# A change to a kernel

A Trainium2 kernel in Tile. Each change is traced through the code before it is run; then its result is given, and at the end why.

## The inputs

From the reference program:

~~~python
D_MODEL = 1024
BATCH = 1
SEQ = 512
DEPTH = 2
PLE_DIM = 256
HEAD_DIM = 64
N_Q_HEADS = 16
N_KV_HEADS = 4
Q_PER_KV = N_Q_HEADS // N_KV_HEADS
WINDOW = 128
BLOCK = 128
ROPE_THETA = 10000.0
ATT_Q = N_Q_HEADS * HEAD_DIM
ATT_KV = N_KV_HEADS * HEAD_DIM
RW_HEADS = 16
RW_HEAD = 64
RW_DIM = RW_HEADS * RW_HEAD
DECAY_RANK = 64
ICLR_RANK = 64
GATE_RANK = 160
RW_SHIFT_COLS = 3 * RW_DIM + DECAY_RANK + ICLR_RANK + GATE_RANK
D_IN = ATT_Q + 2 * ATT_KV + RW_SHIFT_COLS + 2 * D_MODEL
FFN_DIM = 2816
CONV_W = 3
NORM_EPS = 1e-6
GN_EPS = 64e-5
POOL_WINDOWS = (2, 4, 8, 16)
N_POOL_GROUPS = len(POOL_WINDOWS)
POOL_GROUP_DIM = D_MODEL // 8
POOL_DIM = N_POOL_GROUPS * POOL_GROUP_DIM
N_HEADS = D_MODEL // 128
QK_NOPE = 64
QK_ROPE = 32
V_DIM = 64
Q_LORA = 384
KV_LORA = 256
ATTN_DIM = N_HEADS * V_DIM
Q_BLOCK = 128
D_FF = 4 * D_MODEL
N_MOD = 6
EPS = 1e-6
IN_SPLITS = (POOL_DIM, Q_LORA, KV_LORA, QK_ROPE, D_MODEL, D_MODEL)
D_IN_2 = sum(IN_SPLITS)
def setup_inputs(seed=0):
    out = dict(first_inputs(seed))
    for name, value in second_inputs(seed + 1).items():
        if name != "x":
            out[name + "_2"] = value
    return out
def setup_inputs(seed=0):
    import zlib
    import numpy as np
    out = dict(_drawn_inputs(seed))
    spreads = {}
    factors = {'att_sinks': 4.512,
     'rw_gn_b': 5.179,
     'conv_b': 4.865,
     'ln1_g_2': 8.0,
     'ln2_g_2': 8.0,
     'b_ada_2': 6.409,
     'q_norm_g_2': 8.0,
     'w_uq_2': 5.505,
     'kv_norm_g_2': 8.0,
     'w_uk_2': 6.332,
     'pool_scale_2': 8.0,
     'final_g_2': 2.828}
    for name, (base, spread) in spreads.items():
        noise = np.random.default_rng([zlib.crc32(name.encode()), seed]).standard_normal(out[name].shape)
        drawn = base * np.exp(spread * noise) if base else spread * noise
        out[name] = __import__('jax').numpy.asarray(drawn.astype(out[name].dtype))
    for name, factor in factors.items():
        out[name] = (out[name] * factor).astype(out[name].dtype)
    return out
~~~

## The kernel

This version passes the check below. Parts that the changes do not touch are left out, as marked.

~~~python
import math
from contextlib import ExitStack, contextmanager
import numpy as np
import concourse.bass as bass
import concourse.tile as tile
from concourse import mybir
F32 = mybir.dt.float32
F32R = mybir.dt.float32r
I32 = mybir.dt.int32
AF = mybir.ActivationFunctionType
ALU = mybir.AluOpType
PSUM = bass.MemoryType.PSUM
S = 512
D = 1024
# ... lines 15 to 21 stand in the diff
DEC = math.exp(-0.5)
def _cols_of(n):
    return (n + 127) // 128
class Packed:
    def __init__(self):
        self.at = {}
        self.n = 0
    def add(self, name, ncols):
        self.at[name] = (self.n, ncols)
# ... lines 31 to 37 left out
def param_layout():
    pk = Packed()
    for l in range(2):
        for nm, n in (
            ("norm_mix_pre", 8), ("rw_mu", 27), ("rw_w0", 8), ("rw_a0", 8), ("rw_k_k", 8),
            ("rw_k_a", 8), ("rw_r_k", 8), ("rw_gn_w", 8), ("rw_gn_b", 8), ("norm_mix_post", 8),
            ("norm_ffn_pre", 8), ("conv_w", 3 * 2 * NFF), ("conv_b", 2 * NFF),
            ("norm_ffn_post", 8), ("norm_ple", 8), ("att_sinks", 16),
        ):
            pk.add((nm, l), n)
    for l in range(2):
        for nm, n in (
            ("ln1_g_2", 8), ("ln2_g_2", 8), ("b_ada_2", 48), ("q_norm_g_2", 3),
            ("kv_norm_g_2", 2), ("pool_scale_2", 4),
        ):
            pk.add((nm, l), n)
# ... lines 54 to 56 left out
PARAMS = param_layout()
def host_params(inp):
    out = np.zeros((128, PARAMS.n), np.float32)
    for (nm, l), (c0, n) in PARAMS.at.items():
# ... lines 61 to 77 left out
    for nm, n in (
        ("ident", 128), ("bd", 128), ("bdm", 128), ("maska", 128), ("band", 256), ("reset", 512), ("ones", 1), ("ind2", 2), ("indt", 256), ("rec", 64),
        ("rope", 6),
    ):
# ... lines 82 to 84 left out
def host_consts():
# ... lines 86 to 91 left out
    bd = (i[:, None] // 64 == i[None, :] // 64).astype(np.float32)
# ... lines 93 to 127 left out
OFF_K, OFF_V, OFF_RW = 1024, 1280, 1536
OFF_GA, OFF_GB = OFF_RW + 3360, OFF_RW + 3360 + 1024
ROWS = [np.arange(128 * k, 128 * k + 128) for k in range(32)]
def tile_cols(off, j):
    return np.arange(128) + off + 128 * j
class Kern:
    def __init__(self, ctx, tc, stream, params, consts, xt, pt, pos, pos2, w_ada, rwa, out):
# ... lines 135 to 140 left out
        self.raw = {}
# ... lines 142 to 144 left out
        self.cp = self.pool("cp", 1)
        self.wp = self.pool("wp", 1)
        self.hp = self.pool("hp", 1)
    def pool(self, name, bufs, ctx=None, **kw):
        return (ctx or self.ctx).enter_context(
            self.tc.tile_pool(name=name, bufs=bufs, reuse_waits="tile", **kw))
    def t(self, pool, shape, tag, bufs, dt=F32):
        self.n_id += 1
        return pool.tile(list(shape), dt, name=f"{tag}_{self.n_id}", tag=tag, bufs=bufs)
    def ps(self, tag="mm", shape=(128, 512)):
        return self.t(self.pp, shape, tag, self.banks[tag])
    @contextmanager
    def phase(self, name, nw, **banks):
        with ExitStack() as ctx:
            self.nw, self.banks = nw, banks
            self.pp = self.pool(self.name(name + "p"), 1, ctx, space=PSUM)
            yield self.pool(self.name(name), 1, ctx)
# ... lines 162 to 168 stand in the diff
        if g in self.grp or g * GRP // SLAB >= self.stream.shape[0]:
            return
        s = g * GRP // SLAB
        self._slab(s)
        o = (g * GRP % SLAB) * 128
        raw = self.raw[s][:, o:o + GRP * 128]
        hi = self.t(self.wp, [128, GRP * 128], "whi", 5, F32R)
        lo = self.t(self.wp, [128, GRP * 128], "wlo", 5, F32R)
        self.nc.scalar.copy(out=hi, in_=raw)
        eng = self.nc.gpsimd if g % 3 == 2 else self.nc.vector
        eng.tensor_tensor(out=lo, in0=raw, in1=hi, op=ALU.subtract)
        self.grp[g] = (hi, lo)
        if (g + 1) * GRP % SLAB == 0:
            del self.raw[s]
            self.raw[s] = None
    def unit(self, key, l, rows, cols):
        u = len(self.units)
        self.units.append((key, l, rows, cols))
        g = u // GRP
# ... lines 188 to 194 stand in the diff
        return hi, lo, o
    def align(self, n):
        while len(self.units) % n:
            self.unit(None, 0, None, None)
    def mm(self, ps, key, l, cols, xs, rows=None, k0=0, kn=None, first=True, last=True):
        kn = len(xs) if kn is None else kn
        m = len(cols)
        for k in range(k0, k0 + kn):
            rk = ROWS[k] if rows is None else rows[k]
            hi, lo, o = self.unit(key, l, rk, cols)
            K = len(rk)
            xh, xl = xs[k]
            st = first and k == k0
            sp = last and k == k0 + kn - 1
            self.three(ps, hi[:K, o:o + m], lo[:K, o:o + m], xh, xl, st, sp)
    def three(self, ps, ah, al, bh, bl, start, stop):
        mm = self.nc.tensor.matmul
        mm(ps, lhsT=ah, rhs=bh, start=start, stop=False)
        mm(ps, lhsT=ah, rhs=bl, start=False, stop=False)
        mm(ps, lhsT=al, rhs=bh, start=False, stop=stop)
    def par(self, nm, l, j=0, n=1):
        c0, _ = PARAMS.at[nm, l]
        return self.prm[:, c0 + j:c0 + j + n]
    def con(self, nm, j=0, n=None):
        c0, w = CONSTS.at[nm]
        return self.cst[:, c0 + j:c0 + (w if n is None else j + n)]
    def setup(self):
# ... lines 222 to 231 left out
    def trig(self, pool, dst, pos_ap, freq, turn, phase, sign):
# ... lines 233 to 247 left out
        c3 = 2 * math.pi - c1 - c2
# ... lines 249 to 255 left out
    def split(self, src, hi, lo, scale=None):
# ... lines 257 to 263 left out
    def hl(self, pool, tag, bufs, shape=(128, S)):
# ... lines 265 to 270 left out
    def add_sq(self, acc, a, pool):
# ... lines 272 to 276 left out
        sq = self.w(pool)
# ... lines 278 to 282 left out
        p = self.ps("ax")
# ... lines 284 to 292 left out
        p = self.ps("ax")
# ... lines 294 to 297 left out
    def rstd_b(self, acc, pool, scale, eps, tag="rb", bufs=1):
        r = self.rstd(acc, pool, scale, eps)
        p = self.bcast(r)
        rb = self.t(pool, [128, S], tag, bufs)
        self.nc.scalar.copy(out=rb, in_=p)
# ... lines 303 to 307 left out
    def take(self, x, gcol):
        hi, lo = self.hl(self.hp, "h", KT)
        self.split(x, hi, lo, scale=gcol)
        return hi, lo
    def post(self, ys, acc, pool, scale, gcol, p_take=None):
        nc = self.nc
        _, rb = self.rstd_b(acc, pool, scale, 1e-6)
# ... lines 315 to 326 left out
    def derive(self, l):
        nc = self.nc
        dv = self.t(self.cp, [128, 67], "dv", 1)
        nc.vector.tensor_scalar(out=dv[:, 0:27], in0=self.par("rw_mu", l, 0, 27), scalar1=-1.0, scalar2=1.0,
                                op0=ALU.mult, op1=ALU.add)
        for o, nm in ((27, "rw_w0"), (35, "rw_a0"), (43, "rw_k_a"), (59, "norm_ple")):
            nc.vector.tensor_scalar(out=dv[:, o:o + 8], in0=self.par(nm, l, 0, 8), scalar1=0.5, scalar2=None,
                                    op0=ALU.mult)
        nc.vector.tensor_scalar(out=dv[:, 51:59], in0=self.par("rw_k_a", l, 0, 8), scalar1=-0.5, scalar2=1.0,
                                op0=ALU.mult, op1=ALU.add)
        self.dv = dv
    def w(self, pool, cols=S, tag="w", bufs=None):
        t = self.t(pool, [128, 528], tag, self.nw if bufs is None else bufs)
        return t[:, :cols]
    def gate(self, ps, pool, rb=None):
        nc = self.nc
        u = self.w(pool)
        src = ps
        if rb is not None:
            nc.vector.tensor_tensor(out=u, in0=ps, in1=rb, op=ALU.mult)
            src = u
        nc.scalar.activation(out=u, in_=src, func=AF.Tanh, scale=0.5)
        return u
    def dram(self, n, nm):
        return self.tc.dram_tile([n, 128, S], F32, name=self.name(nm))
    def hybrid(self, l, xs, acc, last):
        nc = self.nc
        self.derive(l)
        m1 = self.dram(KT, "m1")
        gb = self.dram(KT, "gb")
        ry = self.dram(KT, "ry")
        with self.phase("att", 6, mm=4, ax=4) as p:
            rs, rb0 = self.rstd_b(acc, p, 1.0 / D, 1e-6)
            rb = self.t(self.hp, [128, S], "rb", 1)
            nc.gpsimd.tensor_copy(out=rb, in_=rb0)
            os = self.attention(l, xs, rs, rb, p)
            for j in range(KT):
                ps = self.ps()
                self.mm(ps, "w_in", l, tile_cols(OFF_GA, j), xs)
                th = self.gate(ps, p, rb)
                ps = self.ps()
# ... lines 368 to 379 stand in the diff
                u = self.w(p)
                nc.sync.dma_start(out=u, in_=ry[j])
                hl = self.hl(p, "ry", KT)
                self.split(u, *hl)
                rs_.append(hl)
            ms = []
            for j in range(KT):
                g, m = self.w(p), self.w(p)
                nc.sync.dma_start(out=g, in_=gb[j])
# ... lines 389 to 394 left out
                self.split(m, *hl, scale=0.5)
                ms.append(hl)
            xs, acc = self.out_post(l, "w_out", ms, p, 1.0 / D, lambda k: self.par("norm_mix_post", l, k),
                                    lambda k: self.par("norm_ffn_pre", l, k))
        with self.phase("ffn", 5, mm=4, ax=4) as p:
            _, rb = self.rstd_b(acc, p, 1.0 / D, 1e-6)
            hid = []
            for j in range(NFF):
                cs = []
                for a in range(2):
                    f = a * NFF + j
                    ps = self.ps()
                    self.mm(ps, "w_up", l, tile_cols(0, f), xs)
                    u = self.w(p, S + 2)
                    nc.gpsimd.memset(u[:, :2], 0.0)
                    nc.vector.tensor_tensor(out=u[:, 2:], in0=ps, in1=rb, op=ALU.mult)
                    c = self.w(p)
                    tap = lambda i: self.par("conv_w", l, 2 * NFF * i + f)
                    nc.scalar.activation(out=c, in_=u[:, 2:], func=AF.Identity, scale=tap(2), bias=self.par("conv_b", l, f))
# ... lines 414 to 421 left out
            xs, acc = self.out_post(l, "w_down", hid, p, 1.0 / D, lambda k: self.par("norm_ffn_post", l, k), None)
        with self.phase("ple", 14, mm=4, ax=4) as p:
# ... lines 424 to 445 left out
            half = lambda k: self.dv[:, 59 + k:60 + k]
# ... lines 447 to 450 left out
    def out_post(self, l, key, ops, pool, scale, gcol, nxt):
        ys, acc = [], None
# ... lines 453 to 459 left out
        return self.post(ys, acc, pool, scale, gcol, p_take=nxt or (lambda k: None))
    def attention(self, l, xs, rs, rb, pool):
# ... lines 462 to 477 left out
        for p in range(2):
            ps = self.ps()
            self.mm(ps, "w_in", l, tile_cols(OFF_K, p), xs)
            h, lo = self.hl(pool, "kk", 2)
# ... lines 482 to 490 left out
            h0, l0, o = self.unit("w_in", l, ROWS[k], tile_cols(OFF_V, 0))
            self.unit("w_in", l, ROWS[k], tile_cols(OFF_V, 1))
# ... lines 493 to 509 left out
        for p in range(2):
            qs = []
            for i in range(4):
                ps = self.ps()
                self.mm(ps, "w_in", l, QORD[4 * p + i], xs)
                h, lo = self.hl(pool, "q", 4)
                rope(ps, h, lo)
                qs.append((h, lo))
            for n in range(4):
# ... lines 519 to 521 left out
                for e in range(2):
                    r0 = 64 * e
                    h0 = 4 * (2 * p + e)
                    sc = [self.ps("ax") for _ in range(2)]
# ... lines 526 to 538 left out
                    nm = self.t(pool, [128, 4], "nm", 3)
                    nc.vector.scalar_tensor_tensor(out=nm, in0=mx, scalar=0.125, in1=sink, op0=ALU.mult, op1=ALU.max)
                    es = self.t(pool, [128, 4], "es", 3)
                    nc.vector.tensor_tensor(out=es, in0=sink, in1=nm, op=ALU.subtract)
                    nc.vector.tensor_scalar(out=nm, in0=nm, scalar1=-1.0, scalar2=None, op0=ALU.mult)
                    nc.scalar.activation(out=es, in_=es, func=AF.Exp)
                    pr = self.t(pool, [128, 4, 256], "pr", 2)
                    sm = self.t(pool, [128, 4], "sm", 3)
                    for i in range(4):
                        nc.scalar.activation(out=pr[:, i, :w], in_=s3[i // 2][:, i % 2, :w], func=AF.Exp, scale=0.125,
                                             bias=nm[:, i:i + 1], accum_out=sm[:, i:i + 1])
# ... lines 550 to 553 left out
                    for kb in range(nk):
                        tp = self.ps("ax")
                        for i in range(4):
                            nc.tensor.transpose(tp[:, 128 * i:128 * i + 128], pr[:, i, 128 * kb:128 * kb + 128], self.con("ident"))
                        pts[e, kb] = self.hl(pool, "pt", 4)
                        self.split(tp, *pts[e, kb])
                o = self.ps("mm")
                st = True
                for e in range(2):
                    for kb in range(nk):
                        b = (n - 1 + kb) if n else 0
                        self.three(o, vh[:, b, p, 64 * e:64 * e + 128], vl[:, b, p, 64 * e:64 * e + 128],
                                   *pts[e, kb], st, e == 1 and kb == nk - 1)
                        st = False
# ... lines 568 to 570 left out
    def shift_mix(self, ps, rb, l, j, pool, out, m=128):
        nc = self.nc
        z = self.w(pool)
        mu, nmu = self.par("rw_mu", l, j), self.dv[:, j:j + 1]
        nc.vector.tensor_tensor(out=z[:m], in0=ps[:m], in1=rb[:m], op=ALU.mult)
# ... lines 576 to 585 stand in the diff
        nc.sync.dma_start(out=g2[:, 0], in_=self.rwa[l, 1])
        nc.sync.dma_start(out=g2[:32, 1], in_=self.rwa[l, 2, :32])
        lr = self.t(pool, [128, S], "lr", 1)
        gd = self.t(pool, [128, 2, S], "gd", 1)
        for j, dst, m in ((0, lr, 128), (1, gd[:, 0], 128), (2, gd[:, 1], 32)):
            ps = self.ps()
            self.mm(ps[:m], "w_in", l, OFF_RW + MU_TILES[j], xs)
            self.shift_mix(ps, rb, l, j, pool, dst, m)
        nc.scalar.activation(out=lr[:64], in_=lr[:64], func=AF.Tanh)
# ... lines 595 to 726 stand in the diff
        for b in range(4):
            nc.tensor.matmul(ps[:, 2 * b:2 * b + 2], lhsT=sq[:, 128 * b:128 * b + 128], rhs=self.con("ind2"), start=True, stop=True)
        q = self.t(pool, [128, 8], "hq", 2)
        if affine is None:
            nc.vector.tensor_scalar(out=q, in0=ps[:, :8], scalar1=1e-24, scalar2=None, op0=ALU.max)
        else:
            nc.vector.tensor_scalar(out=q, in0=ps[:, :8], scalar1=affine[0], scalar2=affine[1], op0=ALU.mult, op1=ALU.add)
        rr = self.t(pool, [128, 8], "hr", 2)
        nc.gpsimd.tensor_tensor(out=rr, in0=q, in1=self.nh[:, :8], op=ALU.pow)
        ps = self.ps("ax")
        for b in range(4):
            nc.tensor.transpose(ps[:2, 128 * b:128 * b + 128], rr[:, 2 * b:2 * b + 2], self.con("ident"))
        hi = self.t(pool, [2, S], "hrh", 1, F32R)
        lo = self.t(pool, [2, S], "hrl", 1, F32R)
        self.split(ps[:2], hi, lo)
        ps = self.ps("ax")
# ... lines 743 to 783 stand in the diff
    def ada(self, l, pool):
        nc = self.nc
        if self.silu is None:
            c = self.par("c_2", 0, 0, 8)
            self.silu = self.t(self.cp, [128, 8], "silu", 1)
            nc.scalar.activation(out=self.silu, in_=c, func=AF.Tanh, scale=0.5)
# ... lines 790 to 792 left out
        ps = self.ps("ax")
        for cb in range(6):
            acc = self.t(pool, [128, 1024], "ada", 2)
# ... lines 796 to 803 left out
            for f in range(8):
                nc.tensor.matmul(ps[:, 8 * cb + f:8 * cb + f + 1], lhsT=acc[:, 128 * f:128 * f + 128],
                                 rhs=self.con("ones"), start=True, stop=True)
        nc.vector.tensor_tensor(out=mod, in0=ps[:, :48], in1=self.par("b_ada_2", l, 0, 48), op=ALU.add)
        for a, nm in ((1, "ln1_g_2"), (4, "ln2_g_2")):
            m = mod[:, 8 * a:8 * a + 8]
            nc.vector.scalar_tensor_tensor(out=m, in0=m, scalar=1.0, in1=self.par(nm, l, 0, 8), op0=ALU.add, op1=ALU.mult)
        self.mods[l] = mod
    def norm2(self, xt, acc, pool, l, a):
        nc = self.nc
        _, rb = self.rstd_b(acc, pool, 1.0 / D, 1e-6)
        mod = self.mods[l]
        xs = []
        for k in range(KT):
# ... lines 818 to 820 left out
            hi, lo = self.hl(self.hp, "h", KT)
# ... lines 822 to 831 left out
    def pool_mixer(self, l, xs, pool):
        nc = self.nc
        out = []
        for g, w in enumerate((2, 4, 8, 16)):
# ... lines 836 to 850 left out
            dh = self.hl(pool, "pd", 2)
# ... lines 852 to 858 left out
    def mla(self, l, xs, pool):
        nc = self.nc
        mm = nc.tensor.matmul
# ... lines 862 to 872 left out
        _, rq = self.rstd_b(acc, pool, 1.0 / 384, 1e-6, tag="rq")
# ... lines 874 to 878 left out
        ps = self.ps()
# ... lines 880 to 887 left out
        for j in range(4):
# ... lines 889 to 894 left out
                pv = [self.ps("ax") for _ in range(4)]
# ... lines 896 to 913 left out
            hs, pts = [], []
            for e in range(2):
# ... lines 916 to 936 left out
                for n in range(4):
                    w = 128 * (n + 1)
                    wm = max(w, 256)
                    sc = self.ps("ax")
# ... lines 941 to 943 left out
                    nm = self.t(pool, [128, 1], "nm", 3)
# ... lines 945 to 951 left out
                    tp = self.ps("ax")
                    for b in range(n + 1):
                        nc.tensor.transpose(tp[:, 128 * b:128 * b + 128], pr[:, 128 * b:128 * b + 128], self.con("ident"))
# ... lines 955 to 968 left out
    def second(self, l, xs, last):
# ... lines 970 to 972 left out
        with self.phase("pl", 14, mm=4, ax=4) as p:
            ys = self.pool_mixer(l, xs, p)
# ... lines 975 to 982 left out
        with self.phase("mla", 8, mm=4, ax=4) as p:
            os = self.mla(l, xs, p)
            ms = []
# ... lines 986 to 996 left out
        with self.phase("out", 8, mm=4, ax=4) as p:
# ... lines 998 to 1013 left out
            xs = self.norm2(xt, acc, p, l, 1)
        with self.phase("ff", 6, mm=4, ax=4) as p:
# ... lines 1016 to 1033 left out
            if last:
                _, rb = self.rstd_b(acc, p, 1.0 / D, 1e-6)
# ... lines 1036 to 1044 left out
    def run(self):
        self.silu, self.mods = None, {}
        self.setup()
        with self.phase("in", 10, mm=4, ax=4) as p:
# ... lines 1049 to 1056 left out
            xs, acc = [], None
# ... lines 1058 to 1061 left out
        for l in range(2):
            got = self.hybrid(l, xs, acc, l == 1)
            xs, acc = got if l == 0 else (got, None)
        for l in range(2):
            xs = self.second(l, xs, l == 1)
def host_stream(units, inp, n_slab):
    out = np.zeros((n_slab, 128, SLAB, 128), np.float32)
    cache = {}
    for u, (key, l, rows, cols) in enumerate(units):
        if key is None:
            continue
        if (key, l) not in cache:
            a = np.asarray(inp[key])[l]
            cache[key, l] = a.reshape(-1, 128) if key == "w_pool_2" else a.reshape(a.shape[0], -1)
        out[u // SLAB, :len(rows), u % SLAB, :len(cols)] = cache[key, l][np.ix_(rows, cols)]
    return out.reshape(n_slab, 128, SLAB * 128)
# ... lines 1078 to 1085 left out
def host_inputs(inp):
    f = lambda a: np.ascontiguousarray(a)
    return {
        "params": host_params(inp),
        "consts": host_consts(),
        "xt": f(np.asarray(inp["x"])[0].T).reshape(KT, 128, S),
        "pt": f(np.asarray(inp["p"])[:, 0].transpose(0, 2, 1)).reshape(2, 2, 128, S),
        "pos": f(np.asarray(inp["positions"])[0]),
        "pos2": f(np.asarray(inp["positions_2"])[0]),
# ... lines 1095 to 1101 stand in the diff
    from concourse.bass_utils import run_bass_kernel_spmd as _run
    arrays = host_inputs(inputs)
    nc = _bacc.Bacc("TRN2", target_bir_lowering=False, num_devices=1)
    ap = {k: nc.dram_tensor(k, a.shape, mybir.dt.from_np(a.dtype), kind="ExternalInput").ap() for k, a in arrays.items()}
    stream = nc.dram_tensor("stream", (N_SLAB, 128, SLAB * 128), F32, kind="ExternalInput").ap()
    out = nc.dram_tensor("out", (KT, 128, S), F32, kind="ExternalOutput").ap()
    with _tile.TileContext(nc) as tc, ExitStack() as ctx:
        k = Kern(ctx, tc, stream, ap["params"], ap["consts"], ap["xt"], ap["pt"], ap["pos"], ap["pos2"],
                 ap["w_ada"], ap["rwa"], out)
        k.run()
# ... lines 1112 to 1114 stand in the diff
~~~

## The check

Each version is built for the chip and then run in the instruction-level simulator with its race detector on. The run must end, and the outputs must be finite and agree with the reference within bounds. A version can fail by a data race, a semaphore race, a deadlock, NaN or inf, wrong values, a read of memory that it has not written, or a refusal by the build. The simulator fills memory that was never written with NaN and refuses most reads of bytes that still belong to an earlier tile. Tile gives a tile its slot at its first write; tiles of one tag take their slots in the order in which the code first writes them, while other ready work may be reordered; a deadlock over slots is found when the kernel is built.

## Change 1, to the kernel above

~~~diff
--- before.py
+++ after.py
@@ -15,7 +15,7 @@
 KT = D // 128
 NEG = -1.0e30
 GRP = 4
-SLAB = 16
+SLAB = 8
 HD = 64
 C = 64
 NCH = S // C
@@ -162,7 +162,7 @@
     def _slab(self, s):
         if s in self.raw or s >= self.stream.shape[0]:
             return
-        r = self.t(self.wp, [128, SLAB * 128], "raw", 2)
+        r = self.t(self.wp, [128, SLAB * 128], "raw", 3)
         self.nc.sync.dma_start(out=r, in_=self.stream[s])
         self.raw[s] = r
     def _group(self, g):
@@ -188,7 +188,7 @@
         if u % GRP == 0:
             for a in range(3):
                 self._group(g + a)
-            self._slab((g + 3) * GRP // SLAB)
+            self._slab((g + 4) * GRP // SLAB)
             self.grp.pop(g - 1, None)
         hi, lo = self.grp[g]
         o = (u % GRP) * 128
@@ -368,12 +368,21 @@
                 self.mm(ps, "w_o_att", l, ROWS[j], os, rows=QORD)
                 nc.vector.scalar_tensor_tensor(out=th, in0=th, scalar=1.0, in1=ps, op0=ALU.add, op1=ALU.mult)
                 nc.sync.dma_start(out=m1[j], in_=th)
-        with self.phase("rw", 11, mm=3, ax=2, sq=2, y=1) as p:
-            self.rwkv(l, xs, rb, p, ry)
-            for j in range(KT):
-                ps = self.ps()
-                self.mm(ps, "w_in", l, tile_cols(OFF_GB, j), xs)
-                nc.sync.dma_start(out=gb[j], in_=self.gate(ps, p, rb))
+        with self.phase("lr", 8, mm=4, ax=4) as p:
+            low = self.rwkv_rank(l, xs, rb, p)
+        with self.phase("rw", 12, mm=3, ax=2, sq=2, y=1) as p:
+            def gate_b(j):
+                def go():
+                    ps = self.ps()
+                    self.mm(ps, "w_in", l, tile_cols(OFF_GB, j), xs)
+                    nc.sync.dma_start(out=gb[j], in_=self.gate(ps, p, rb))
+                return go
+            self.n_s = 0
+            self.sts = []
+            for i in range(3):
+                self.sts.append(self.t(p, [128, 2, 128], "s", 3))
+                nc.gpsimd.memset(self.sts[i], 0.0)
+            self.rwkv(l, xs, rb, p, low, ry, [gate_b(j) for j in range(KT)])
         with self.phase("mix", 14, mm=4, ax=4) as p:
             rs_ = []
             for j in range(KT):
@@ -576,10 +585,9 @@
         nc.scalar.activation(out=out[:m], in_=z[:m], func=AF.Copy, scale=nmu[:m])
         nc.vector.scalar_tensor_tensor(out=out[:m, 1:S], in0=z[:m, 0:S - 1], scalar=mu[:m], in1=out[:m, 1:S],
                                        op0=ALU.mult, op1=ALU.add)
-    def rwkv(self, l, xs, rb, pool, ry):
+    def rwkv_rank(self, l, xs, rb, pool):
         nc = self.nc
         mm = nc.tensor.matmul
-        ident = self.con("ident")
         wa = self.t(pool, [128, 1024], "wa", 1)
         nc.sync.dma_start(out=wa, in_=self.rwa[l, 0])
         g2 = self.t(pool, [128, 2, 1024], "g2", 1)
@@ -595,132 +603,278 @@
         for a, m in ((0, 128), (1, 32)):
             nc.scalar.activation(out=gd[:m, a], in_=gd[:m, a], func=AF.Tanh, scale=0.5)
             nc.gpsimd.tensor_scalar(out=gd[:m, a], in0=gd[:m, a], scalar1=0.5, scalar2=0.5, op0=ALU.mult, op1=ALU.add)
+        ud, td, gg = self.dram(8, "ud"), self.dram(8, "td"), self.dram(8, "gg")
+        dv = self.dv
         for j in range(8):
-            r, k = self.w(pool), self.w(pool)
-            v = self.t(pool, [128, 64 + S], "v", 2)
-            nc.gpsimd.memset(v[:, :64], 0.0)
-            for a, dst in ((0, r), (1, k), (2, v[:, 64:])):
+            jc = slice(128 * j, 128 * j + 128)
+            ps = self.ps("ax")
+            mm(ps, lhsT=wa[:64, jc], rhs=lr[:64], start=True, stop=True)
+            u = self.w(pool)
+            nc.scalar.activation(out=u, in_=ps, func=AF.Tanh, scale=0.5, bias=dv[:, 27 + j:28 + j])
+            nc.gpsimd.tensor_scalar(out=u, in0=u, scalar1=1.0, scalar2=None, op0=ALU.add)
+            nc.sync.dma_start(out=ud[j], in_=u)
+            ps = self.ps("ax")
+            mm(ps, lhsT=wa[64:, jc], rhs=lr[64:], start=True, stop=True)
+            u = self.w(pool)
+            nc.scalar.activation(out=u, in_=ps, func=AF.Tanh, scale=0.5, bias=dv[:, 35 + j:36 + j])
+            nc.sync.dma_start(out=td[j], in_=u)
+            ps = self.ps("ax")
+            mm(ps, lhsT=g2[:, 0, jc], rhs=gd[:, 0], start=True, stop=False)
+            mm(ps, lhsT=g2[:32, 1, jc], rhs=gd[:32, 1], start=False, stop=True)
+            u = self.w(pool)
+            nc.scalar.copy(out=u, in_=ps)
+            nc.sync.dma_start(out=gg[j], in_=u)
+        return ud, td, gg
+    def weave(self, *lists):
+        todo = [(i + 0.5) / len(x) for x in lists for i in range(len(x))]
+        who = [(k, i) for k, x in enumerate(lists) for i in range(len(x))]
+        for _, (k, i) in sorted(zip(todo, who)):
+            lists[k][i]()
+    def rwkv(self, l, xs, rb, pool, low, ry, fill):
+        sts = [dict(q=q) for q in range(4)]
+        pj = [self.rw_proj(l, xs, rb, pool, st) for st in sts]
+        nf = len(fill) // 4
+        self.weave(pj[0])
+        self.weave(self.rw_prep(l, pool, low, sts[0]), pj[1])
+        for q in range(4):
+            st = sts[q]
+            nxt = self.rw_prep(l, pool, low, sts[q + 1]) if q < 3 else []
+            self.weave(self.rw_inv(pool, st), pj[q + 1] if 0 < q < 3 else [], fill[nf * q:nf * q + nf])
+            self.weave(self.rw_seq(pool, st), nxt)
+            self.weave(self.rw_gn(l, pool, low, st, ry))
+    def rw_proj(self, l, xs, rb, pool, st):
+        nc = self.nc
+        def one(e, a, nm):
+            def go():
+                j = 2 * st["q"] + e
+                if nm == "v":
+                    v = self.t(pool, [128, 64 + S], "v", 4)
+                    nc.gpsimd.memset(v[:, :64], 0.0)
+                    st[nm, e], dst = v, v[:, 64:]
+                else:
+                    st[nm, e] = dst = self.w(pool)
                 ps = self.ps()
                 self.mm(ps, "w_in", l, tile_cols(OFF_RW + 1024 * a, j), xs)
                 self.shift_mix(ps, rb, l, 3 + 8 * a + j, pool, dst)
-            self.rwkv_heads(l, j, r, k, v, wa, g2, lr, gd, pool, ry)
-    def rwkv_heads(self, l, j, r, k, v, wa, g2, lr, gd, pool, ry):
+            return go
+        return [one(e, a, nm) for e in range(2) for a, nm in ((1, "k"), (0, "r"), (2, "v"))]
+    def rw_prep(self, l, pool, low, st):
+        nc = self.nc
+        mm = nc.tensor.matmul
+        ud, td, gg = low
+        dv = self.dv
+        c3 = lambda a: a.rearrange("p (c t) -> p c t", c=NCH)
+        out = []
+        for e in range(2):
+            j = 2 * st["q"] + e
+            pa = lambda nm, j=j: self.par(nm, l, j)
+            def decay(e=e, j=j):
+                u = self.w(pool)
+                nc.sync.dma_start(out=u, in_=ud[j])
+                L = self.w(pool)
+                nc.vector.tensor_tensor_scan(out=L, data0=self.con("reset"), data1=u, initial=0.0, op0=ALU.mult, op1=ALU.add)
+                P = self.t(pool, [128, NCH, C + 1], "P", 2)
+                nc.gpsimd.memset(P[:, :, 0:1], 1.0)
+                nc.scalar.activation(out=P[:, :, 1:], in_=c3(L), func=AF.Exp, scale=-0.5 * DEC)
+                nc.scalar.activation(out=L, in_=L, func=AF.Exp, scale=0.5 * DEC)
+                if e == 0:
+                    st["pc"] = self.t(pool, [128, 2, NCH], "pc", 2)
+                nc.gpsimd.tensor_copy(out=st["pc"][:, e], in_=P[:, :, C])
+                st["P", e], st["Pi", e] = P, L
+            def norm(e=e, pa=pa):
+                k = st["k", e]
+                sq = self.w(pool)
+                nc.scalar.activation(out=sq, in_=k, func=AF.Square, scale=pa("rw_k_k"))
+                R = self.head_rsqrt(sq, pool, None)
+                kn = self.w(pool)
+                nc.vector.scalar_tensor_tensor(out=kn, in0=k, scalar=pa("rw_k_k"), in1=R, op0=ALU.mult, op1=ALU.mult)
+                st["kn", e] = kn
+            def ab(e=e, j=j, pa=pa):
+                k, r, kn, P, Pi = (st[x, e] for x in ("k", "r", "kn", "P", "Pi"))
+                st["AR", e] = AR = self.t(pool, [128, NCH, 2, C], "AR", 4)
+                st["BK", e] = BK = self.t(pool, [128, NCH, 2, C], "BK", 3)
+                ti = self.w(pool)
+                nc.sync.dma_start(out=ti, in_=td[j])
+                nc.vector.scalar_tensor_tensor(out=AR[:, :, 0], in0=c3(kn), scalar=-0.5, in1=P[:, :, 0:C], op0=ALU.mult, op1=ALU.mult)
+                nc.gpsimd.tensor_tensor(out=kn, in0=kn, in1=Pi, op=ALU.mult)
+                nc.vector.scalar_tensor_tensor(out=BK[:, :, 0], in0=c3(ti), scalar=1.0, in1=c3(kn), op0=ALU.add, op1=ALU.mult)
+                nc.scalar.activation(out=ti, in_=ti, func=AF.Identity, scale=dv[:, 43 + j:44 + j], bias=dv[:, 51 + j:52 + j])
+                nc.vector.tensor_tensor(out=k, in0=k, in1=ti, op=ALU.mult)
+                nc.vector.tensor_tensor(out=BK[:, :, 1], in0=c3(k), in1=c3(Pi), op=ALU.mult)
+                nc.gpsimd.tensor_tensor(out=AR[:, :, 1], in0=c3(r), in1=P[:, :, 1:], op=ALU.mult)
+            def tri(half, e=e):
+                def go():
+                    AR, BK = st["AR", e], st["BK", e]
+                    if ("A", half) not in st:
+                        st["A", half] = self.t(pool, [128, 4, 4, 128], "A", 3)
+                    A = st["A", half]
+                    for h in range(2):
+                        hs = slice(64 * h, 64 * h + 64)
+                        ps = self.ps("ax").rearrange("p (c x) -> p c x", c=4)
+                        for a in range(4):
+                            c = 4 * half + a
+                            mm(ps[:, a], lhsT=BK[hs, c].rearrange("p a t -> p (a t)"),
+                               rhs=AR[hs, c].rearrange("p a t -> p (a t)"), start=True, stop=True)
+                        nc.vector.tensor_tensor(out=A[:, :, 2 * e + h], in0=ps,
+                                                in1=self.con("maska").unsqueeze(1).to_broadcast([128, 4, 128]), op=ALU.mult)
+                return go
+            def bonus(e=e, pa=pa):
+                k, r, v = st["k", e], st["r", e], st["v", e]
+                nc.vector.scalar_tensor_tensor(out=k, in0=r, scalar=pa("rw_r_k"), in1=k, op0=ALU.mult, op1=ALU.mult)
+                ps = self.ps("ax")
+                mm(ps, lhsT=self.con("bd"), rhs=k, start=True, stop=True)
+                bo = self.w(pool)
+                nc.vector.tensor_tensor(out=bo, in0=ps, in1=v[:, 64:], op=ALU.mult)
+                if "bo" not in st:
+                    st["bo"] = self.dram(2, "bo")
+                nc.sync.dma_start(out=st["bo"][e], in_=bo)
+            out += [norm, decay, ab, tri(0), tri(1), bonus]
+        return out
+    def rw_inv(self, pool, st):
+        nc = self.nc
+        v = {}
+        nl = 64
+        def gather():
+            dd = self.tc.dram_tile([2, 2, 16, 32, 32], F32, name=self.name("invd"))
+            for half in range(2):
+                A = st["A", half].rearrange("p c h x -> p (c h) x")
+                for d in range(2):
+                    ds = slice(32 * d, 32 * d + 32)
+                    nc.sync.dma_start(out=dd[half, d].rearrange("u s t -> s u t"), in_=A[ds, :, ds])
+            v["M"] = self.t(pool, [nl, 32, 32], "lM", 1)
+            nc.sync.dma_start(out=v["M"], in_=dd.rearrange("a d u s t -> (a d u) s t"))
+            v["R"] = R = self.t(pool, [nl, 32, 32], "lR", 1)
+            nc.gpsimd.memset(R, 0.0)
+            nc.gpsimd.memset(R.rearrange("p s t -> p (s t)")[:, ::33], 1.0)
+        def pivots(ms):
+            def go():
+                M, R = v["M"], v["R"]
+                for m in ms:
+                    n = 32 - m
+                    tmp = self.t(pool, [nl, 256], "lt", 2)[:, :m * n].rearrange("p (s t) -> p s t", s=m)
+                    nc.vector.tensor_tensor(out=tmp, in0=M[:, :m, m:m + 1].to_broadcast([nl, m, n]),
+                                            in1=R[:, m:m + 1, m:].to_broadcast([nl, m, n]), op=ALU.mult)
+                    nc.vector.tensor_tensor(out=R[:, :m, m:], in0=R[:, :m, m:], in1=tmp, op=ALU.add)
+            return go
+        def scatter():
+            dr = self.tc.dram_tile([2, 2, 16, 32, 32], F32, name=self.name("invr"))
+            nc.sync.dma_start(out=dr.rearrange("a d u s t -> (a d u) s t"), in_=v["R"])
+            for half in range(2):
+                A = st["A", half].rearrange("p c h x -> p (c h) x")
+                for d in range(2):
+                    ds = slice(32 * d, 32 * d + 32)
+                    nc.sync.dma_start(out=A[ds, :, ds], in_=dr[half, d].rearrange("u s t -> s u t"))
+        def off(half):
+            def go():
+                A = st["A", half].rearrange("p c h x -> p (c h) x")
+                T = self.t(pool, [64, 16, 32], "t1", 2)
+                nc.vector.transpose(out=T[:32], in_=A[:32, :, :32])
+                ps = self.ps("ax").rearrange("p (u t) -> p u t", u=16)
+                for u in range(16):
+                    nc.tensor.matmul(ps[32:64, u], lhsT=A[:32, u, 32:64], rhs=T[:32, u], start=True, stop=True)
+                nc.scalar.copy(out=T[32:], in_=ps[32:64])
+                ps = self.ps("ax").rearrange("p (u t) -> p u t", u=16)
+                for u in range(16):
+                    nc.tensor.matmul(ps[:32, u], lhsT=T[32:, u], rhs=A[32:64, u, 32:64], start=True, stop=True)
+                nc.vector.tensor_copy(out=A[:32, :, 32:64], in_=ps[:32])
+            return go
+        ms = list(range(31, 0, -1))
+        return [gather] + [pivots(ms[i:i + 4]) for i in range(0, 31, 4)] + [scatter, off(0), off(1)]
+    def rw_seq(self, pool, st):
         nc = self.nc
         mm = nc.tensor.matmul
         ident = self.con("ident")
-        jc = slice(128 * j, 128 * j + 128)
-        dv = self.dv
-        pa = lambda nm: self.par(nm, l, j)
-        c3 = lambda a: a.rearrange("p (c t) -> p c t", c=NCH)
-        ps = self.ps("ax")
-        mm(ps, lhsT=wa[:64, jc], rhs=lr[:64], start=True, stop=True)
-        u = self.w(pool)
-        nc.scalar.activation(out=u, in_=ps, func=AF.Tanh, scale=0.5, bias=dv[:, 27 + j:28 + j])
-        nc.gpsimd.tensor_scalar(out=u, in0=u, scalar1=1.0, scalar2=None, op0=ALU.add)
-        L = self.w(pool)
-        nc.vector.tensor_tensor_scan(out=L, data0=self.con("reset"), data1=u, initial=0.0, op0=ALU.mult, op1=ALU.add)
-        P = self.t(pool, [128, NCH, C + 1], "P", 2)
-        nc.gpsimd.memset(P[:, :, 0:1], 1.0)
-        nc.scalar.activation(out=P[:, :, 1:], in_=c3(L), func=AF.Exp, scale=-0.5 * DEC)
-        Pi = self.w(pool)
-        nc.scalar.activation(out=Pi, in_=L, func=AF.Exp, scale=0.5 * DEC)
-        ps = self.ps("ax")
-        mm(ps, lhsT=wa[64:, jc], rhs=lr[64:], start=True, stop=True)
-        ti = self.w(pool)
-        nc.scalar.activation(out=ti, in_=ps, func=AF.Tanh, scale=0.5, bias=dv[:, 35 + j:36 + j])
-        sq = self.w(pool)
-        nc.scalar.activation(out=sq, in_=k, func=AF.Square, scale=pa("rw_k_k"))
-        R = self.head_rsqrt(sq, pool, None)
-        kn = self.w(pool)
-        nc.vector.scalar_tensor_tensor(out=kn, in0=k, scalar=pa("rw_k_k"), in1=R, op0=ALU.mult, op1=ALU.mult)
-        AR = self.t(pool, [128, NCH, 2, C], "AR", 3)
-        BK = self.t(pool, [128, NCH, 2, C], "BK", 2)
-        nc.vector.scalar_tensor_tensor(out=AR[:, :, 0], in0=c3(kn), scalar=-0.5, in1=P[:, :, 0:C], op0=ALU.mult, op1=ALU.mult)
-        nc.gpsimd.tensor_tensor(out=kn, in0=kn, in1=Pi, op=ALU.mult)
-        nc.vector.scalar_tensor_tensor(out=BK[:, :, 0], in0=c3(ti), scalar=1.0, in1=c3(kn), op0=ALU.add, op1=ALU.mult)
-        nc.scalar.activation(out=ti, in_=ti, func=AF.Identity, scale=dv[:, 43 + j:44 + j], bias=dv[:, 51 + j:52 + j])
-        nc.gpsimd.tensor_tensor(out=k, in0=k, in1=ti, op=ALU.mult)
-        nc.vector.tensor_tensor(out=BK[:, :, 1], in0=c3(k), in1=c3(Pi), op=ALU.mult)
-        nc.vector.tensor_tensor(out=AR[:, :, 1], in0=c3(r), in1=P[:, :, 1:], op=ALU.mult)
-        nc.vector.scalar_tensor_tensor(out=k, in0=r, scalar=pa("rw_r_k"), in1=k, op0=ALU.mult, op1=ALU.mult)
-        ps = self.ps("ax")
-        mm(ps, lhsT=self.con("bd"), rhs=k, start=True, stop=True)
-        bonus = self.w(pool, tag="bo", bufs=3)
-        nc.vector.tensor_tensor(out=bonus, in0=ps, in1=v[:, 64:], op=ALU.mult)
-        A = self.t(pool, [128, NCH, 2, 128], "A", 2)
-        for c in range(0, NCH, 4):
-            pss = [self.ps("ax").rearrange("p (c x) -> p c x", c=4) for h in range(2)]
-            for a in range(4):
-                for h in range(2):
-                    hs = slice(64 * h, 64 * h + 64)
-                    mm(pss[h][:, a], lhsT=BK[hs, c + a].rearrange("p a t -> p (a t)"),
-                       rhs=AR[hs, c + a].rearrange("p a t -> p (a t)"), start=True, stop=True)
-            for h in range(2):
-                nc.vector.tensor_tensor(out=A[:, c:c + 4, h], in0=pss[h],
-                                        in1=self.con("maska").unsqueeze(1).to_broadcast([128, 4, 128]), op=ALU.mult)
-        self.invert(A.rearrange("p c h x -> p (c h) x"), pool)
-        y = self.ps("y", (128, NCH, C))
-        s0 = None
-        for c in range(NCH):
-            if c % 2 == 0:
-                bt = self.t(pool, [128, 2, 128], "bt", 2)
-                uv = self.t(pool, [128, 2, 128], "uv", 2)
-                ps = self.ps("ax").rearrange("p (a c x) -> p a c x", a=2, c=2)
-                for a in range(2):
-                    nc.tensor.transpose(ps[:, 0, a], BK[:, c + a].rearrange("p a t -> p (a t)"), ident)
-                    nc.tensor.transpose(ps[:, 1, a], v[:, 64 * (c + a):64 * (c + a) + 128], ident)
-                nc.gpsimd.memset(uv[:64], 0.0)
-                nc.scalar.copy(out=bt, in_=ps[:, 0])
-                nc.scalar.copy(out=uv[64:], in_=ps[64:, 1])
-            a = c % 2
-            g = self.ps("sq")
-            for h in range(2):
-                hs = slice(64 * h, 64 * h + 64)
-                mm(g[:64, hs], lhsT=A[:, c, h, :64], rhs=uv[:, a, hs], start=s0 is None or h == 0, stop=s0 is None)
-            if s0 is not None:
-                mm(g[:64, :128], lhsT=AR[:, c, 0], rhs=s0, start=False, stop=True)
-            gs = self.t(pool, [64, 128], "gs", 2)
-            nc.scalar.copy(out=gs, in_=g[:64, :128])
-            for h in range(2):
-                hs = slice(64 * h, 64 * h + 64)
-                mm(g[:64, 128 + 64 * h:192 + 64 * h], lhsT=A[:64, c, h, :64], rhs=gs[:, hs], start=True, stop=True)
-            nc.vector.tensor_copy(out=uv[:64, a], in_=g[:64, 128:256])
-            if c < NCH - 1:
-                mm(g[:, 256:384], lhsT=bt[:, a], rhs=uv[:, a], start=True, stop=True)
-                s1 = self.t(pool, [128, 128], "s", 3)
-                nc.gpsimd.memset(s1, 0.0)
+        hs = [slice(64 * h, 64 * h + 64) for h in range(4)]
+        st["s"] = None
+        def pair(c):
+            AR, BK = [st["AR", e] for e in range(2)], [st["BK", e] for e in range(2)]
+            bt = self.t(pool, [128, 2, 2, 128], "bt", 2)
+            uv = self.t(pool, [128, 2, 2, 128], "uv", 2)
+            nc.gpsimd.memset(uv[:64], 0.0)
+            for a in range(2):
+                ps = self.ps("ax").rearrange("p (a e x) -> p a e x", a=2, e=2)
+                for e in range(2):
+                    nc.tensor.transpose(ps[:, 0, e], BK[e][:, c + a].rearrange("p a t -> p (a t)"), ident)
+                    nc.tensor.transpose(ps[:, 1, e], st["v", e][:, 64 * (c + a):64 * (c + a) + 128], ident)
+                nc.scalar.copy(out=bt[:, a], in_=ps[:, 0])
+                nc.scalar.copy(out=uv[64:, a], in_=ps[64:, 1])
+            st["bt"], st["uv"] = bt, uv
+        def chunk(c):
+            def go():
+                if c % 2 == 0:
+                    pair(c)
+                a, half, ca = c % 2, c // 4, c % 4
+                A = st["A", half]
+                bt, uv, s0 = st["bt"], st["uv"], st["s"]
+                uva = uv[:, a].rearrange("p e x -> p (e x)")
+                AR = [st["AR", e] for e in range(2)]
+                if ca == 0:
+                    st["y"] = self.ps("y", (128, 2, 4, C))
+                y = st["y"]
+                g = self.ps("sq")
+                for h in range(4):
+                    mm(g[:64, hs[h]], lhsT=A[:, ca, h, :64], rhs=uva[:, hs[h]], start=s0 is None or h == 0, stop=s0 is None)
                 if s0 is not None:
-                    sp = self.t(pool, [128, 128], "sp", 2)
-                    nc.gpsimd.tensor_scalar(out=sp, in0=s0, scalar1=P[:, c, C:C + 1], scalar2=None, op0=ALU.mult)
-                for h in range(2):
-                    hs = slice(64 * h, 64 * h + 64)
-                    gh, pc = g[hs, 256 + 64 * h:320 + 64 * h], P[hs, c, C:C + 1]
-                    if s0 is None:
-                        nc.vector.tensor_scalar(out=s1[hs, hs], in0=gh, scalar1=pc, scalar2=None, op0=ALU.mult)
-                    else:
-                        nc.vector.scalar_tensor_tensor(out=s1[hs, hs], in0=gh, scalar=pc, in1=sp[hs, hs], op0=ALU.mult, op1=ALU.add)
-            if s0 is not None:
-                mm(y[:, c], lhsT=s0, rhs=AR[:, c, 1], start=True, stop=False)
-            for h in range(2):
-                hs = slice(64 * h, 64 * h + 64)
-                mm(y[hs, c], lhsT=uv[:, a, hs], rhs=A[:, c, h, 64:], start=s0 is None, stop=True)
-            s0 = s1
-        ys = self.w(pool)
-        nc.scalar.copy(out=ys, in_=y.rearrange("p c t -> p (c t)"))
-        ps = self.ps("ax")
-        mm(ps, lhsT=self.con("bdm"), rhs=ys, start=True, stop=True)
-        nc.vector.tensor_tensor(out=ys, in0=ys, in1=ps, op=ALU.subtract)
-        sq = self.w(pool)
-        nc.scalar.activation(out=sq, in_=ys, func=AF.Square)
-        R = self.head_rsqrt(sq, pool, (1.0 / 64, 64e-5))
-        nc.vector.tensor_tensor(out=ys, in0=ys, in1=R, op=ALU.mult)
-        nc.scalar.activation(out=ys, in_=ys, func=AF.Identity, scale=pa("rw_gn_w"), bias=pa("rw_gn_b"))
-        nc.gpsimd.tensor_tensor(out=ys, in0=ys, in1=bonus, op=ALU.add)
-        ps = self.ps("ax")
-        mm(ps, lhsT=g2[:, 0, jc], rhs=gd[:, 0], start=True, stop=False)
-        mm(ps, lhsT=g2[:32, 1, jc], rhs=gd[:32, 1], start=False, stop=True)
-        nc.vector.tensor_tensor(out=ys, in0=ys, in1=ps, op=ALU.mult)
-        nc.sync.dma_start(out=ry[j], in_=ys)
+                    for e in range(2):
+                        mm(g[:64, 128 * e:128 * e + 128], lhsT=AR[e][:, c, 0], rhs=s0[:, e], start=False, stop=e == 1)
+                gs = self.t(pool, [64, 256], "gs", 2)
+                nc.scalar.copy(out=gs, in_=g[:64, :256])
+                for h in range(4):
+                    mm(g[:64, 256 + 64 * h:320 + 64 * h], lhsT=A[:64, ca, h, :64], rhs=gs[:, hs[h]], start=True, stop=True)
+                nc.vector.tensor_copy(out=uva[:64], in_=g[:64, 256:])
+                if c < NCH - 1:
+                    d = self.ps("sq")
+                    s1 = self.sts[self.n_s % 3]
+                    self.n_s += 1
+                    for e in range(2):
+                        mm(d[:, 128 * e:128 * e + 128], lhsT=bt[:, a, e], rhs=uv[:, a, e], start=True, stop=True)
+                    if s0 is not None:
+                        sp = self.t(pool, [128, 2, 128], "sp", 2)
+                        for e in range(2):
+                            nc.gpsimd.tensor_scalar(out=sp[:, e], in0=s0[:, e], scalar1=st["pc"][:, e, c:c + 1], scalar2=None, op0=ALU.mult)
+                    for e in range(2):
+                        for h in range(2):
+                            x = hs[h]
+                            dh, pc = d[x, 128 * e + 64 * h:128 * e + 64 * h + 64], st["pc"][x, e, c:c + 1]
+                            if s0 is None:
+                                nc.vector.tensor_scalar(out=s1[x, e, x], in0=dh, scalar1=pc, scalar2=None, op0=ALU.mult)
+                            else:
+                                nc.vector.scalar_tensor_tensor(out=s1[x, e, x], in0=dh, scalar=pc, in1=sp[x, e, x], op0=ALU.mult, op1=ALU.add)
+                    st["s"] = s1
+                for e in range(2):
+                    if s0 is not None:
+                        mm(y[:, e, ca], lhsT=s0[:, e], rhs=AR[e][:, c, 1], start=True, stop=False)
+                    for h in range(2):
+                        mm(y[hs[h], e, ca], lhsT=uva[:, hs[2 * e + h]], rhs=A[:, ca, 2 * e + h, 64:], start=s0 is None, stop=True)
+                if ca == 3:
+                    for e in range(2):
+                        if half == 0:
+                            st["ys", e] = self.w(pool)
+                        nc.scalar.copy(out=st["ys", e][:, 256 * half:256 * half + 256], in_=y[:, e].rearrange("p c t -> p (c t)"))
+            return go
+        return [chunk(c) for c in range(NCH)]
+    def rw_gn(self, l, pool, low, st, ry):
+        nc = self.nc
+        def one(e):
+            def go():
+                j = 2 * st["q"] + e
+                bo, g = self.w(pool), self.w(pool)
+                nc.sync.dma_start(out=bo, in_=st["bo"][e])
+                nc.sync.dma_start(out=g, in_=low[2][j])
+                ys = st["ys", e]
+                ps = self.ps("ax")
+                nc.tensor.matmul(ps, lhsT=self.con("bdm"), rhs=ys, start=True, stop=True)
+                nc.vector.tensor_tensor(out=ys, in0=ys, in1=ps, op=ALU.subtract)
+                sq = self.w(pool)
+                nc.scalar.activation(out=sq, in_=ys, func=AF.Square)
+                R = self.head_rsqrt(sq, pool, (1.0 / 64, 64e-5))
+                nc.vector.tensor_tensor(out=ys, in0=ys, in1=R, op=ALU.mult)
+                nc.scalar.activation(out=ys, in_=ys, func=AF.Identity, scale=self.par("rw_gn_w", l, j), bias=self.par("rw_gn_b", l, j))
+                nc.gpsimd.tensor_tensor(out=ys, in0=ys, in1=bo, op=ALU.add)
+                nc.gpsimd.tensor_tensor(out=ys, in0=ys, in1=g, op=ALU.mult)
+                nc.sync.dma_start(out=ry[j], in_=ys)
+            return go
+        return [one(0), one(1)]
     def head_rsqrt(self, sq, pool, affine):
         nc = self.nc
         ps = self.ps("ax")
@@ -743,41 +897,6 @@
         nc.tensor.matmul(ps, lhsT=self.indt[:2, 0], rhs=hi, start=True, stop=False)
         nc.tensor.matmul(ps, lhsT=self.indt[:2, 0], rhs=lo, start=False, stop=True)
         return ps
-    def invert(self, A, pool):
-        nc = self.nc
-        nu = A.shape[1]
-        dd = self.tc.dram_tile([2, nu, 32, 32], F32, name=self.name("invd"))
-        for d in range(2):
-            ds = slice(32 * d, 32 * d + 32)
-            nc.sync.dma_start(out=dd[d].rearrange("u s t -> s u t"), in_=A[ds, :, ds])
-        M = self.t(pool, [2 * nu, 32, 32], "lM", 1)
-        nc.sync.dma_start(out=M, in_=dd.rearrange("d u s t -> (d u) s t"))
-        R = self.t(pool, [2 * nu, 32, 32], "lR", 1)
-        nc.gpsimd.memset(R, 0.0)
-        nc.gpsimd.memset(R.rearrange("p s t -> p (s t)")[:, ::33], 1.0)
-        for m in range(31, 0, -1):
-            n = 32 - m
-            tmp = self.t(pool, [2 * nu, 256], "lt", 2)[:, :m * n].rearrange("p (s t) -> p s t", s=m)
-            nc.vector.tensor_tensor(out=tmp, in0=M[:, :m, m:m + 1].to_broadcast([2 * nu, m, n]),
-                                    in1=R[:, m:m + 1, m:].to_broadcast([2 * nu, m, n]), op=ALU.mult)
-            nc.vector.tensor_tensor(out=R[:, :m, m:], in0=R[:, :m, m:], in1=tmp, op=ALU.add)
-        dr = self.tc.dram_tile([2, nu, 32, 32], F32, name=self.name("invr"))
-        nc.sync.dma_start(out=dr.rearrange("d u s t -> (d u) s t"), in_=R)
-        for d in range(2):
-            ds = slice(32 * d, 32 * d + 32)
-            nc.sync.dma_start(out=A[ds, :, ds], in_=dr[d].rearrange("u s t -> s u t"))
-        T1 = self.t(pool, [64, nu, 32], "t1", 1)
-        O = T1
-        for u0 in range(0, nu, 16):
-            nc.vector.transpose(out=T1[:32, u0:u0 + 16], in_=A[:32, u0:u0 + 16, :32])
-        ps = self.ps("ax").rearrange("p (u t) -> p u t", u=nu)
-        for u in range(nu):
-            nc.tensor.matmul(ps[32:64, u], lhsT=A[:32, u, 32:64], rhs=T1[:32, u], start=True, stop=True)
-        nc.scalar.copy(out=O[32:], in_=ps[32:64])
-        ps = self.ps("ax").rearrange("p (u t) -> p u t", u=nu)
-        for u in range(nu):
-            nc.tensor.matmul(ps[:32, u], lhsT=O[32:, u], rhs=A[32:64, u, 32:64], start=True, stop=True)
-        nc.vector.tensor_copy(out=A[:32, :, 32:64], in_=ps[:32])
     def name(self, s):
         self.n_id += 1
         return f"{s}_{self.n_id}"
@@ -1095,7 +1214,7 @@
         "rwa": host_rwa(inp),
         "w_ada": f(np.asarray(inp["w_ada_2"]).reshape(2, KT, 128, 6, 1024).transpose(0, 3, 1, 2, 4)),
     }
-N_SLAB = 267
+N_SLAB = 533
 def kernel(**inputs):
     import concourse.bacc as _bacc
     import concourse.tile as _tile
@@ -1112,3 +1231,4 @@
     arrays["stream"] = host_stream(k.units, inputs, N_SLAB)
     r = _run(nc, [arrays], core_ids=[0])
     return np.ascontiguousarray(r.results[0]["out"].reshape(D, S).T).reshape(1, S, D)
+MARKS = ["setup", "trig", "hybrid", "second", "attention", "rwkv", "rwkv_rank", "post", "out_post", "norm2", "ada", "mla", "pool_mixer"]
~~~

### Trace

1. The diff in order.
 - `SLAB` goes 16 to 8, tag "raw" goes 2 to 3 buffers, and the prefetch becomes `(g + 4) * GRP // SLAB`.
 - In `hybrid`, a phase "lr" is added. Phase "rw" has w=12 and banks mm 3, ax 2, sq 2, y 1. Three hand-kept state tiles are added, and the gate-b work becomes closures.
 - `rwkv` is split into `rwkv_rank` (DRAM ud, td, gg), `weave`, `rw_proj`, `rw_prep`, `rw_inv`, `rw_seq` and `rw_gn`. Tags are v 4, AR 4, BK 3, A 3, P 2, pc 2, bt 2, uv 2, gs 2, sp 2, t1 2.
 - `invert` is removed. `N_SLAB` goes 267 to 533, and `MARKS` is added.

2. Stream. At g=0, groups 0, 1, 2 need slabs 0, 0, 1, and the prefetch takes slab 4//2 = 2. After group 1 is split, slab 0 is dropped by `self.raw[s] = None`. At g=1, group 3 ends slab 1 and the prefetch is 5//2 = 2, already present. At g=2, group 4 uses slab 2 and the prefetch is 3. At most three slabs are held, against three buffers. Raw bytes fall from 2 x 8192 to 3 x 4096 per partition.

3. Unit count. 267 x 16 = 4272 and 533 x 8 = 4264. A tight 267 means 4257 to 4272 units, and a tight 533 means 4257 to 4264. The moved `mm` calls take 8 units each and none is added or lost, so the total does not change. Whether it is at most 4264 depends on lines left out. Both constants are consistent with one count. `host_stream` reads `k.units`, so the new order of weights follows the code.

4. Phase "lr". Is every byte of `lr` and `gd` written before it is read? `shift_mix` writes `lr` on 128 rows, `gd[:, 0]` on 128 and `gd[:, 1]` on 32, and the last matmul reads `gd[:32, 1]`. Closed. `ud`, `td` and `gg` are each written for all j before `rw_prep` and `rw_gn` load them. PSUM is 4 + 4 = 8 banks here, and 3 + 2 + 2 + 1 = 8 in "rw".

5. `weave` sorts by (i + 0.5)/len. Closures in `rw_prep` bind `e`, `j` and `pa` by default arguments, so they do not see later loop values. `pj[1]` runs beside prep 0, `pj[2]` in q=1 and `pj[3]` in q=2. Each projection precedes its prep.

6. Tag w, 12 slots. In prep 0 beside pj 1, four tiles k/r of pair 0 are live, then kn, L, u and the new k, giving about 8. In seq 0 beside prep 1, there are four k/r, two ys and at most three temporaries, giving 9. Below 12. Tag v: pair q and pair q+1 hold 2 + 2 = 4 against 4. AR: 2 + 2 = 4 against 4.

7. State tiles. `self.sts` are zeroed once, and only diagonal blocks `s1[x, e, x]` are written after that. The off-diagonal zeros therefore persist, and three tiles rotate with tracked accesses. Each pair sets `st["s"] = None` and skips s0 at chunk 0. Closed.

8. PSUM flags in `g`. With s0 present, h=0 has start=True and h=1..3 have start=False. The Trainium skill's PSUM page says the first clears the bits of the whole bank over the quadrants written, and a matmul without it overwrites where a bit is clear. So columns 64 to 255 are overwritten, then `AR` times s0 adds to them. The second product starts after `gs` is copied, and clears bits, not data. The state product now has its own tile `d`. Closed.

9. Tag A, 3 slots, in `self.weave(self.rw_seq(pool, st), nxt)` at q=0. Both halves of pair 0 are live. Pair 1's half 0 takes slot three at tri(0), e=0, time 3.5/12 = 0.292. Half 1 at 4.5/12 = 0.375 needs pair 0's half 0 back, whose last read is chunk 3 at 3.5/8 = 0.4375. Can chunk 3 run while that write waits? The two ax tiles of tri(1) may be stuck full, but chunk 3 is odd and calls no `pair`. It uses sq, y, gs, sp and state tiles, and its A reads come before its ys copies. No tile of a shared tag stands between, so chunk 3 can go first. This one resolves.

10. Tag BK, 3 slots, same weave. Who holds them?
 - Pair 0's BK[0] and BK[1] are read by `nc.tensor.transpose(ps[:, 0, e], BK[e][:, c + a]...)` in `pair(c)` for c = 0, 2, 4, 6. Their last read is in chunk 6, at 6.5/8 = 0.8125.
 - Pair 1's BK[0] is first written by ab, e=0, at 2.5/12 = 0.208, in slot three. It is next needed by seq 1, so it stays held.
 - Pair 1's BK[1] is first written by ab, e=1, at index 8: 8.5/12 = 0.708. That is a fourth live tile against `"BK", 3`.
 So this write waits for pair 0's BK to be released by `pair(6)`.

11. Can `pair(6)` run ahead of it, as chunk 3 could in step 9? Code order from there is chunk 5 (0.6875), ab e=1 (0.708), tri(0) e=1 (9.5/12 = 0.792), chunk 6 (0.8125). tri(0) takes `ps = self.ps("ax")`, and its first write is `mm(ps[:, a], lhsT=BK[hs, c]..., ...)`, which reads pair 1's BK[1]. `pair(6)` then takes `ps = self.ps("ax")` for its transposes. Tiles of one tag are first written in code order, so the ax tiles of `pair(6)` cannot be written before those of tri(0).
 The cycle is: BK[1] of pair 1 waits for the transposes of `pair(6)`; those wait behind tri(0)'s ax tiles; those wait for BK[1] of pair 1. Even a free ax slot does not help, since the order of first writes binds.

12. Is there an earlier release of BK? `pair(6)` covers c + a = 6 and 7, so chunks 6 and 7 of both BK tiles are read only there. Pair 1's own BK[0] is read by `pair` only in seq 1, after this whole weave. No slot can come free, and the cycle does not depend on timing.

13. Remaining places. pc: two live against 2. P: each is last read in its own ab, so two suffice. bt and uv: one pair of chunks ends before the next but one. In `off`, T[:32] and T[32:] are written before they are read. In `rw_gn`, the bonus DRAM tile is written in `bonus` one weave earlier. SBUF growth in "rw" is roughly 7 KiB before the 4 KiB saved on raw; the total cannot be formed from the printed lines.

14. Weighing. The stream, state, PSUM flags and w counts close. The BK shortage is met on every schedule, in layer 0 during the first sequence weave, and the build's slot allocation meets it before any value is computed. The forecast is a deadlock over slots, found when the kernel is built.

Verdict before the run: it deadlocks (chance of passing: 6 in 100).

### Result

The version deadlocked.

~~~text
DeadlockException: Deadlock detected!
Tile dv_2469_11382 (needed by I-11383, InstTensorScalarPtr from kernel.py::330) is waiting for a slot of tag 'dv' of pool 'cp' (bufs=1); all of that tag's slots are held by dv_54_202.
Tile v_945_4329 (needed by I-4330, InstMemset from kernel.py::652) is waiting for a slot of tag 'v' of pool 'rw_585' (bufs=4); all of that tag's slots are held by v_605_2808, v_629_2929, v_675_3122, v_721_3319.
Tile mm_946_4331 (needed by I-4338, InstMatmult from kernel.py::212) is waiting for a slot of tag 'mm' of pool 'rwp_584' (bufs=3); all of that tag's slots are held by mm_907_4163, mm_923_4227, mm_930_4266.
Tile raw_987_4500 (needed by I-4501, InstDMACopy from kernel.py::166) is waiting for a slot of tag 'raw' of pool 'wp' (bufs=3); all of that tag's slots are held by raw_949_4336, raw_965_4400, raw_980_4461.
Tile whi_966_4414 (needed by I-4416, InstTensorCopy from kernel.py::177) is waiting for a slot of tag 'whi' of pool 'wp' (bufs=5); all of that tag's slots are held by whi_931_4267, whi_934_4285, whi_947_4332, whi_950_4350, whi_963_4396.
Tile lR_1125_5187 (needed by I-5188, InstMemset from kernel.py::747) is waiting for a slot of tag 'lR' of pool 'rw_585' (bufs=1); all of that tag's slots are held by lR_905_4159.
Tile P_1245_5755 (needed by I-5756, InstMemset from kernel.py::677) is waiting for a slot of tag 'P' of pool 'rw_585' (bufs=2); all of that tag's slots are held by P_1025_4727, P_1077_4965.
Tile BK_863_3973 (needed by I-3978, InstTensorScalarPtr from kernel.py::700) is waiting for a slot of tag 'BK' of pool 'rw_585' (bufs=3); all of that tag's slots are held by BK_659_3046, BK_707_3245, BK_812_3736.
Tile uv_1038_4788 (needed by I-4789, InstMemset from kernel.py::793) is waiting for a slot of tag 'uv' of pool 'rw_585' (bufs=2); all of that tag's slots are held by uv_1016_4683, uv_868_3996.
If the tiles on a line above must be live at the same time, raise bufs= for their tag or give some of them another tag.
[cut]
~~~

## Trying a fix

Steps 10 and 11 found it: the BK line names BK_863, pair 1's second BK written at line 700, waiting with all three slots held by pair 0's BK_659 and BK_707 and pair 1's BK_812. The cut list's other lines are likely consequences.

~~~diff
--- before.py
+++ after.py
@@ -641,6 +641,6 @@
             nxt = self.rw_prep(l, pool, low, sts[q + 1]) if q < 3 else []
             self.weave(self.rw_inv(pool, st), pj[q + 1] if 0 < q < 3 else [], fill[nf * q:nf * q + nf])
-            self.weave(self.rw_seq(pool, st), nxt)
-            self.weave(self.rw_gn(l, pool, low, st, ry))
+            self.weave(self.rw_seq(pool, st), nxt[:8])
+            self.weave(self.rw_gn(l, pool, low, st, ry), nxt[8:])
     def rw_proj(self, l, xs, rb, pool, st):
         nc = self.nc
~~~

The second ab, both its tri calls and its bonus now follow chunk 7, so pair(6) frees two BK tiles first, and three slots serve all pairs. Tri(1) of e=0 moves to 0.5625, behind chunk 3. Tag w peaks near 9 of 12, and SBUF does not grow. What remains is a value fault that the deadlock hid. Chance of passing: 80 in 100.

The patched version passed the check.

The run bears out that the second `ab` now gets its BK slot; that two are free by then follows from the code order. The patched version was not run on a chip. The patch cures the fault for the check and keeps three slots. It gives up the overlap of the second `ab`, its `tri` calls and its `bonus` with `rw_seq`; in code order they are now woven with `rw_gn`. A fourth BK slot, 4096 more bytes per partition, would be another place to mend, which no run tested.

## Why change 1 failed

The deciding rule comes from the checker's description: tiles of one tag are first written in code order, so a free "ax" slot does not let `pair(6)` pass `tri(0)`. The message shows the slot shortage; its printed part, which is cut, has no "ax" line, so that part of the cycle rests on the code and this rule. Before the change, `rwkv_heads` took one BK tile per call against two slots and read it for the last time before the next call, so the code order never held too many.

On a chip. The build stops while the instructions are being ordered, so no program exists and nothing reaches a chip.

The trace in hindsight. The forecast was right. Steps 10 and 11 decided it: the BK count and the ax order.

Step 12 says chunks 6 and 7 of both BK tiles "are read only there". `tri(1)` of pair 0 reads them too, earlier, so `pair(6)` is their last reader and the conclusion stands. Step 10 says pair 1's BK[0] "is next needed by seq 1". `tri(0)` and `tri(1)` for e=0 read it earlier in the same weave, but seq 1 reads it again, so it stays held.

Step 13 says growth is "roughly 7 KiB". The printed tags of the "rw" phase give 32960 bytes added less 24768 removed, which is 8192 bytes, before the 4096 saved on raw. The same step says the bonus DRAM tile is written "one weave earlier" than `rw_gn`. In the failing version it is written three weaves earlier for pair 0 and four for the others, still before it is read.

Step 3 left the unit count to lines left out, and step 13 left the space total open. The patched version changes neither the weight units nor any tile size, and it passed, so the slab count and the space suffice. The values that the deadlock had hidden agree with the reference too, and no second fault showed.

To carry over. When work for the next item is woven into the current one, count each tag's live tiles at every first write. For a tile that must wait, check whether the release it needs sits behind another shared tag, such as a PSUM tag, whose earlier tile depends on that waiting tile.
